# A change to a kernel

A Trainium2 kernel in raw Bass. Each change is traced through the code before it is run; then its result is given, and at the end why.

## The inputs

From the reference program:

~~~python
D_MODEL = 1024
BATCH = 1
SEQ = 1024
DEPTH = 2
DEC_BATCH = 8
DEC_SEQ = 16
PAST_LEN = 2048
CHUNK = 64
N_MIXERS = 2
N_CONV_LAYERS = (DEPTH + 1) // 2
N_HGRN_LAYERS = DEPTH // 2
CONV_K = 31
HG_HEADS = 8
HG_DK = D_MODEL // HG_HEADS
HG_DV = D_MODEL // HG_HEADS
HG_BLOCK = 16
D_FF = 2816
FFN_K = 3
EPS = 1e-6
kernel_name = 'hybrid_conformer_hgrn2_stream_step'
_drawn_inputs = setup_inputs
def setup_inputs(seed: int = 0) -> dict:
    key = jax.random.key(seed)
    ks = iter(jax.random.split(key, 32))
    def nrm(shape, scale):
        return jax.random.normal(next(ks), shape, jnp.float32) * scale
    D, F = D_MODEL, D_FF
    NC, NH = N_CONV_LAYERS, N_HGRN_LAYERS
    return {
        'x_prompt': nrm((BATCH, SEQ, D), 1.0),
        'x_sample': nrm((DEC_BATCH, DEC_SEQ, D), 1.0),
        'cache_conv': nrm((NC, DEC_BATCH, CONV_K - 1, D), 0.5),
        'state_hgrn': nrm((NH, DEC_BATCH, HG_HEADS, HG_DK, HG_DV), 0.5),
        'cache_ffn': nrm((DEPTH, DEC_BATCH, FFN_K - 1, 2 * F), 1.0),
        'norm_mix_w': 1.0 + nrm((DEPTH, D), 0.02),
        'norm_ffn_w': 1.0 + nrm((DEPTH, D), 0.02),
        'norm_final_w': 1.0 + nrm((D,), 0.02),
        'cv_w_pw1': nrm((NC, D, 2 * D), D ** -0.5),
        'cv_b_pw1': nrm((NC, 2 * D), 0.02),
        'cv_w_dw': nrm((NC, CONV_K, D), CONV_K ** -0.5),
        'cv_b_dw': nrm((NC, D), 0.02),
        'cv_ln_g': 1.0 + nrm((NC, D), 0.02),
        'cv_ln_b': nrm((NC, D), 0.02),
        'cv_w_pw2': nrm((NC, D, D), D ** -0.5),
        'cv_b_pw2': nrm((NC, D), 0.02),
        'hg_w_in': nrm((NH, D, 4 * D), D ** -0.5),
        'hg_lb_logits': nrm((NH, D), 0.5),
        'hg_norm_w': 1.0 + nrm((NH, D), 0.02),
        'hg_w_o': nrm((NH, D, D), D ** -0.5),
        'ff_w_up': nrm((DEPTH, D, 2 * F), D ** -0.5),
        'ff_b_up': nrm((DEPTH, 2 * F), 0.02),
        'ff_w_dw': nrm((DEPTH, FFN_K, 2 * F), FFN_K ** -0.5),
        'ff_b_dw': nrm((DEPTH, 2 * F), 0.02),
        'ff_w_down': nrm((DEPTH, F, D), F ** -0.5),
        'ff_b_down': nrm((DEPTH, D), 0.02),
    }
def setup_inputs(seed=0):
    import zlib
    import numpy as np
    out = dict(_drawn_inputs(seed))
    spreads = {}
    factors = {'norm_final_w': 8.2,
     'cv_ln_g': 2.974,
     'cv_ln_b': 3.327,
     'hg_norm_w': 22.359,
     'cv_b_pw2': 2.715,
     'ff_b_dw': 3.55,
     'ff_b_down': 2.781}
    for name, (base, spread) in spreads.items():
        noise = np.random.default_rng([zlib.crc32(name.encode()), seed]).standard_normal(out[name].shape)
        drawn = base * np.exp(spread * noise) if base else spread * noise
        out[name] = __import__('jax').numpy.asarray(drawn.astype(out[name].dtype))
    for name, factor in factors.items():
        out[name] = (out[name] * factor).astype(out[name].dtype)
    return out
~~~

## The kernel

This version passes the check below. Parts that the changes do not touch are left out, as marked.

~~~python
from contextlib import ExitStack
import concourse.bass as bass
from concourse import mybir
ALU = mybir.AluOpType
ACT = mybir.ActivationFunctionType
F32 = mybir.dt.float32
F32R = mybir.dt.float32r
U8 = mybir.dt.uint8
P = 128
D = 1024
SEQ = 1024
NB, NS = 8, 16
T = SEQ + NB * NS
KD = D // P
CONV_K = 31
HIST = CONV_K - 1
FF = 2816
FT = FF // P
FGROUPS = FT // 2
HEADS = 8
EPS = 1e-6
NCH = 3
CW = T // NCH
LAST_PROMPT = SEQ - 2 * CW
TCH = T // P
PCH = SEQ // P
FFN_UNITS = 2 * FT + FT
FFN_TILES = 2 * FT + FGROUPS * KD
HG_UNITS, HG_TILES = 5, 26
# ... lines 30 to 32 left out
U_HG = U_F0 + FFN_UNITS
U_F1 = U_HG + HG_UNITS * HEADS
UNITS = U_F1 + FFN_UNITS
T_PW1 = 0
T_LN = T_PW1 + 2 * KD
T_PW2 = T_LN + 2
T_F0 = T_PW2 + KD
T_HG = T_F0 + FFN_TILES
T_F1 = T_HG + HG_TILES * HEADS
TILES = T_F1 + FFN_TILES
M_N0, M_F0, M_HG = 0, 3, 6
M_F1 = M_HG + 3 + HEADS
M_FIN = M_F1 + 3
P_N0, P_LN, P_F0, P_HG, P_F1 = (KD * n for n in range(5))
Q_N0, Q_F0, Q_HG, Q_F1, Q_FIN = (KD * n for n in range(5))
(C_MIX0, C_MIX1, C_FFN0, C_FFN1, C_FIN, C_BA, C_BG, C_BDW, C_LNG, C_LNB, C_BPW2, C_BD0, C_BD1,
 C_LB, C_HGN) = range(15)
NPAR = 15
# ... lines 51 to 56 stand in the diff
    def inc(self, ins):
        self.n += 1
        return ins.then_inc(self.sem, 1)
    def now(self):
        return self.n + self.i * self.per if self.per else self.n
    def enter(self, i, per):
        self.i, self.per, self.start = i, per, self.n
    def leave(self, times):
        assert self.n - self.start == self.per, (self.n - self.start, self.per)
        self.n = self.start + self.per * times
        self.i = self.per = 0
def build(nc, d_w, d_x, d_par, d_taps, d_ffp, d_fhist, d_chist, d_state, d_const, d_mask,
          o_y, o_convp, o_convs, o_hgp, o_hgs, o_ffn):
    with ExitStack() as ctx:
        def sb(name, shape, dt=F32):
            return ctx.enter_context(nc.sbuf_tensor(name, shape, dt))
        def sem(name):
            return ctx.enter_context(nc.semaphore(name))
        X = sb("X", [P, KD, T])
# ... lines 76 to 78 left out
        WH = sb("WH", [P, 2, 1024], F32R)
        WL = sb("WL", [P, 2, 1024], F32R)
        GH = sb("GH", [P, 2, T], F32R)
        GL = sb("GL", [P, 2, T], F32R)
        RSTD = sb("RSTD", [P, T])
        PAR = sb("PAR", [P, NPAR, KD])
        CONST = sb("CONST", [P, 2 * P + NB])
        IDENT = CONST[:, 0:P]
        ONES = CONST[:, P:2 * P]
        ROWM = CONST[:, 2 * P:2 * P + NB]
        SMALL = sb("SMALL", [P, 2 + 2 * KD + TCH])
# ... lines 90 to 92 left out
        R9 = SMALL[:, 1 + 2 * KD:1 + 2 * KD + TCH]
# ... lines 94 to 96 left out
        at = [0]
# ... lines 98 to 110 left out
        at[0] = 0
        EXT = 2 + SEQ + NB * (2 + NS)
        CE = EXT - 2
        SQ = cut(2, T)
        ACC = cut(T)
        at[0] = 0
# ... lines 117 to 124 left out
        at[0] = 0
        QF = cut(T)
        KR = cut(T)
        FG = cut(T)
        TOT = cut(T)
        GATE = cut(T)
        VK = cut(TCH, P)
        VT = cut(TCH, P)
        SC = cut(TCH, P)
        ST = cut(PCH, P)
        SIN = cut(NB, P)
# ... lines 136 to 142 stand in the diff
        def ps(n):
            return PS[:, (n % 2) * NCH:(n % 2 + 1) * NCH, 0:CW]
        def ps_bank(n, c):
            return PS[:, (n % 2) * NCH + c, 0:CW]
        def pieces(v):
            return v.rearrange("p (c w) -> p c w", c=NCH)
        def ps_prompt(n):
            return (PS[:, (n % 2) * NCH:(n % 2) * NCH + 2, 0:CW], ps_bank(n, 2)[:, 0:LAST_PROMPT])
        def ps_streams(n):
            return ps_bank(n, 2)[:, LAST_PROMPT:CW].rearrange("p (b s) -> p b s", b=NB)
        raw_ld = [sem("raw_ld0"), sem("raw_ld1")]
        w_hi = sem("w_hi")
        w_split = sem("w_split")
        ps_full = sem("ps_full")
        ps_free = [sem("ps_free0"), sem("ps_free1")]
        mb_full = sem("mb_full")
        mb_free = sem("mb_free")
# ... lines 160 to 165 left out
        state_in, state_out = sem("state_in"), sem("state_out")
# ... lines 167 to 185 left out
        ca_done = sem("ca_done")
        silu_done = sem("silu_done")
        g_rdy = sem("g_rdy")
        g_hi = sem("g_hi")
# ... lines 190 to 195 stand in the diff
        y_rdy = sem("y_rdy")
        def third(k):
            return slice(k * CW, (k + 1) * CW)
        def lin(i, per, c):
            return i * per + c if per else c
        def full(eng, n, i=0, per=0):
            eng.wait_ge(ps_full, lin(i, per, n + 1))
        def emptied(eng, n, i=0, per=0):
            eng.wait_ge(ps_free[n % 2], lin(i, per // 2, n // 2 + 1))
        def unit_tile(u):
            def ffn(x, t0):
                if x == 0:
                    return t0
                j, k = divmod(x - 1, 6)
                ups = 3 if j == FGROUPS - 1 else 4
                return t0 + 1 + 12 * j + (k if k < ups else ups + 3 + 4 * (k - ups))
            if u < U_PW2:
                return T_PW1 + u
            if u < U_F0:
                return T_PW2 + u - U_PW2
# ... lines 216 to 223 stand in the diff
        def _(sp):
            def load(u, s):
                sp.dma_start(WRAW[:, s, :], d_w[u]).then_inc(raw_ld[s], 16)
            sp.dma_start(X[:, 0, :], d_x[0]).then_inc(x_in[0], 16)
# ... lines 228 to 231 left out
            with sp.Fori(1, UNITS // 2) as i:
                for s in range(2):
                    sp.wait_ge(w_split, i * 2 + (s - 1))
# ... lines 235 to 237 left out
        def _(pool):
            def split(u, i=0, per=0, used=None):
                s = u % 2
                pool.wait_ge(raw_ld[s], lin(i, 8 * per, 16 * (u // 2 + 1)))
                if used is None and u >= 2:
                    used = (unit_tile(u - 2) + 1, 0)
                if used is not None:
                    pool.wait_ge(ps_full, lin(i, used[1], used[0]))
                one = WRAW[:, s, 0:1]
                nc.gpsimd.tensor_tensor(PAD, one, one, ALU.mult)
                nc.gpsimd.tensor_copy(WH[:, s, :], WRAW[:, s, :]).then_inc(w_hi, 1)
                pool.wait_ge(w_hi, lin(i, per, u + 1))
                nc.gpsimd.tensor_tensor(WL[:, s, :], WRAW[:, s, :], WH[:, s, :].bitcast(F32),
                                        ALU.subtract).then_inc(w_split, 1)
            def squares(q0):
                for m in range(KD):
# ... lines 254 to 256 left out
                    else:
                        pool.wait_ge(sq_add, q0 + m)
                        nc.gpsimd.tensor_tensor(ACC, ACC, SQ[:, m % 2, :], ALU.add).then_inc(sq_add, 1)
            def loop(first, times, u, per_u, per_t):
                with pool.Fori(first, times) as i:
                    for k in range(per_u):
                        v = u + k + per_u * first
                        before = unit_tile(v - 2) + 1 - per_t * first
                        assert unit_tile(v - 2 + per_u) + 1 - per_t * (first + 1) == before
                        split(u + k, i, per_u, (before, per_t))
            def ffn(u0, q0):
# ... lines 268 to 273 left out
                for u in range(u0 + 1 + 6 * (FGROUPS - 1), u0 + FFN_UNITS):
                    split(u)
            split(0)
            split(1)
            squares(Q_N0)
            loop(1, KD, U_PW1, 2, 2)
            for u in range(U_PW2, U_F0):
                split(u)
            ffn(U_F0, Q_F0)
# ... lines 283 to 291 stand in the diff
        def _(pe):
            def free_slot(n, i=0, per=0):
                if per or n >= 2:
                    pe.wait_ge(ps_free[n % 2], lin(i, per // 2, n // 2))
            def product(n, parts, lows=None):
                last = len(parts) - 1
                for k, (wh, wl, xh, xl) in enumerate(parts):
                    if lows is not None:
                        pe.wait_ge(x_lo, lows + k + 1)
                    for q, (w, x) in enumerate(((wh, xh), (wh, xl), (wl, xh))):
                        for c in range(NCH):
                            ins = nc.tensor.matmul(ps_bank(n, c), w, x[:, third(c)],
                                                   start=(k == 0 and q == 0), stop=(k == last and q == 2))
                return ins
            def big(n, u, i=0, per_n=0, per_u=0, lows=None):
                pe.wait_ge(w_split, lin(i, per_u, u + 1))
                free_slot(n, i, per_n)
                s = u % 2
                parts = [(WH[:, s, k * P:(k + 1) * P], WL[:, s, k * P:(k + 1) * P],
                          XH[:, k, :], XL[:, k, :]) for k in range(KD)]
                product(n, parts, lows).then_inc(ps_full, 1)
            def stats(m0, q0):
                pe.wait_ge(sq_add, q0 + KD)
                for c in range(NCH):
                    if m0 + c >= 2:
                        pe.wait_ge(mb_free, m0 + c - 1)
                    nc.tensor.matmul(MB[:, (m0 + c) % 2, 0:CW], ONES, ACC[:, third(c)],
                                     start=True, stop=True).then_inc(mb_full, 1)
            def ffn(t0, u0, m0, q0, p0, g0):
                def down(n, u, j, per_n, per_u, gates, per_g):
                    pe.wait_ge(g_lo, lin(j, per_g, gates))
                    for m in range(KD):
# ... lines 324 to 328 left out
                        product(n + m, [(WH[:, v % 2, a + k * P:a + (k + 1) * P],
                                         WL[:, v % 2, a + k * P:a + (k + 1) * P],
                                         GH[:, k, :], GL[:, k, :]) for k in range(2)]).then_inc(ps_full, 1)
# ... lines 332 to 349 left out
            for k in range(KD):
                pe.wait_ge(conv_done, k + 1)
                for c in range(NCH):
                    ins = nc.tensor.matmul(ps_bank(T_LN, c), ONES, X[:, k, third(c)],
                                           start=(k == 0), stop=(k == KD - 1))
            ins.then_inc(ps_full, 1)
            free_slot(T_LN + 1)
            for k in range(KD):
                pe.wait_ge(ysq_rdy, k + 1)
                for c in range(NCH):
                    ins = nc.tensor.matmul(ps_bank(T_LN + 1, c), ONES, SQ[:, k % 2, third(c)],
                                           start=(k == 0), stop=(k == KD - 1))
                ins.then_inc(ysq_used if k < KD - 1 else ps_full, 1)
# ... lines 363 to 420 stand in the diff
                for c in range(TCH):
# ... lines 422 to 444 stand in the diff
        def _(act):
            A = nc.scalar.activation
            ac = Count(av)
            def split_x(q0, p0, gain, source, late=None):
                def high(m):
                    A(XH[:, m, :], X[:, m, :], ACT.Identity, scale=PAR[:, gain, m:m + 1]).then_inc(x_hi, 1)
                for m in range(KD):
# ... lines 452 to 456 left out
                    A(SQ[:, m % 2, :], X[:, m, :], ACT.Square).then_inc(sq_rdy, 1)
# ... lines 458 to 461 left out
            def rms(m0):
                for c in range(NCH):
                    act.wait_ge(mb_full, m0 + c + 1)
                    A(RSTD[:, third(c)], MB[:, (m0 + c) % 2, 0:CW], ACT.Sqrt, bias=EPSC, scale=1.0 / D
                      ).then_inc(mb_free, 1)
            act.dma_start(PAR[:], d_par).then_inc(const_in, 16)
# ... lines 468 to 470 left out
            A(OMLB, LB, ACT.Exp).then_inc(lb_exp, 1)
# ... lines 472 to 508 left out
            def ffn(layer, t0, m0, q0, p0, gain, g0, late=None):
# ... lines 510 to 515 left out
                def tap(n, slot, half, i, per_n, per_s, gates, per_g):
                    emptied(act, n, i, per_n)
                    act.wait_ge(g_rdy, lin(i, per_g, gates)) if per_g or gates else None
                    at = bass.ds(lin(i, per_s, slot), 1) if per_s else slice(slot, slot + 1)
# ... lines 520 to 529 left out
                def high(f, i, per, done, per_t):
                    act.wait_ge(g_rdy, lin(i, per, f + 1))
                    act.wait_ge(ps_full, lin(i, per_t, done))
                    A(GH[:, (f - g0) % 2, :], GT, ACT.Copy).then_inc(g_hi, 1)
# ... lines 534 to 551 left out
                with act.Fori(0, FGROUPS - 1) as j:
                    ac.enter(j, 4)
                    group(j, False)
                    ac.leave(FGROUPS - 1)
                group(FGROUPS - 1, True)
                act.wait_ge(av, ac.now())
                act.dma_start(o_ffn[layer], UOUT).then_inc(ffn_out, 16)
            ffn(0, T_F0, M_F0, Q_F0, P_F0, C_FFN0, 0, late=T_F0 - 1)
            split_x(Q_HG, P_HG, C_MIX1, x_final(T_HG))
# ... lines 561 to 593 stand in the diff
            rms(M_FIN)
            for m in range(KD):
                act.wait_ge(y_rdy, m + 1)
# ... lines 597 to 600 left out
        def _(dve):
            V = nc.vector
            dc = Count(dv)
            def mine():
                dve.wait_ge(dv, dc.now())
            V.memset(EPSC, EPS).then_inc(eps_rdy, 1)
            dve.wait_ge(const_in, 32)
            V.tensor_tensor(LB, PAR[:, C_LB, :], PAR[:, C_LB, :], ALU.subtract).then_inc(lb_in, 1)
# ... lines 609 to 616 left out
            def low(p0, gain, m):
                dve.wait_ge(x_hi, p0 + m + 1)
                V.scalar_tensor_tensor(out=XL[:, m, :], in0=X[:, m, :], scalar=PAR[:, gain, m:m + 1],
                                       in1=XH[:, m, :].bitcast(F32), op0=ALU.mult, op1=ALU.subtract
                                       ).then_inc(x_lo, 1)
            def rstd(m0):
                for c in range(NCH):
                    dve.wait_ge(mb_free, m0 + c + 1)
                    dc.inc(V.reciprocal(RSTD[:, third(c)], RSTD[:, third(c)]))
                mine()
            def scaled(n, dst, free=True):
                ins = V.tensor_tensor(pieces(dst), ps(n), pieces(RSTD[:]), ALU.mult)
                return ins.then_inc(ps_free[n % 2], 1) if free else ins
# ... lines 630 to 686 left out
            def add(n, m, bias=None, i=0, per=0):
                full(dve, n, i, per)
                if bias is None:
                    ins = V.tensor_tensor(pieces(X[:, m, :]), ps(n), pieces(X[:, m, :]), ALU.add)
                else:
                    ins = V.scalar_tensor_tensor(out=pieces(X[:, m, :]), in0=ps(n), scalar=PAR[:, bias, m:m + 1],
                                                 in1=pieces(X[:, m, :]), op0=ALU.add, op1=ALU.add)
                ins.then_inc(ps_free[n % 2], 1)
# ... lines 695 to 781 left out
            tot, at = {}, 0
# ... lines 783 to 785 left out
            def blocks(l):
                if l == 0:
                    return FG.rearrange("p (b h) -> p b h", h=2)
                a, w = tot[l]
                return TOT[:, a:a + w].rearrange("p (b h) -> p b h", h=2)
            rstd(M_HG)
            dve.wait_ge(ffn_out, 16)
            dve.wait_ge(mask_in, 16)
            dc.inc(V.memset(SC, 0.0))
# ... lines 795 to 856 stand in the diff
                        mine()
                        ins = V.scalar_tensor_tensor(out=ST[:, c, :], in0=ST[:, c - 1, :],
                                                     scalar=TOT[:, a + c:a + c + 1], in1=new,
# ... lines 860 to 899 stand in the diff
                V.scalar_tensor_tensor(out=X[:, m, :], in0=X[:, m, :], scalar=PAR[:, C_FIN, m:m + 1],
                                       in1=RSTD[:], op0=ALU.mult, op1=ALU.mult).then_inc(y_rdy, 1)
def kernel(x_prompt, x_sample, cache_conv, state_hgrn, cache_ffn,
# ... lines 903 to 909 left out
    def tiles(w):
# ... lines 911 to 918 left out
    stream = []
# ... lines 920 to 922 left out
    def ffn_units(layer):
        up = units(arr(ff_w_up)[layer])
        down = tiles(arr(ff_w_down)[layer])
        out = [up[0]]
        for j in range(FGROUPS):
            out += [up[FT + 2 * j], up[2 * j + 1], up[FT + 2 * j + 1]]
            if j < FGROUPS - 1:
                out.append(up[2 * j + 2])
            two = down[:, :, 2 * j:2 * j + 2, :]
            for half in range(2):
                out.append(two[4 * half:4 * half + 4].transpose(1, 0, 2, 3).reshape(P, 1024))
        return out
    stream += ffn_units(0)
    w_in, w_o = units(arr(hg_w_in)[0]), tiles(arr(hg_w_o)[0])
    for h in range(HEADS):
        stream += [w_in[k * HEADS + h] for k in range(4)]
        stream.append(w_o[:, :, h, :].transpose(1, 0, 2).reshape(P, 1024))
    stream += ffn_units(1)
    assert len(stream) == UNITS
    x = np.concatenate([arr(x_prompt)[0], arr(x_sample).reshape(NB * NS, D)])
    x = x.T.reshape(KD, P, T)
    vecs = [arr(norm_mix_w)[0], arr(norm_mix_w)[1], arr(norm_ffn_w)[0], arr(norm_ffn_w)[1], arr(norm_final_w),
            arr(cv_b_pw1)[0, :D], arr(cv_b_pw1)[0, D:], arr(cv_b_dw)[0], arr(cv_ln_g)[0], arr(cv_ln_b)[0],
# ... lines 946 to 948 left out
    order = np.arange(2 * FT).reshape(2, FT).T.reshape(-1)
    ffp = np.stack([arr(ff_w_dw)[:, 0], arr(ff_w_dw)[:, 1], arr(ff_w_dw)[:, 2], arr(ff_b_up), arr(ff_b_dw)], 1)
    ffp = channels(ffp)[..., order].transpose(0, 2, 3, 1)
# ... lines 952 to 960 left out
    mask = np.stack(masks, 1)
    nc = bacc.Bacc("TRN2", target_bir_lowering=False, num_devices=1)
    arrays, args = {}, []
    ins = {"w": np.stack(stream), "x": x, "par": par, "taps": taps, "ffp": ffp, "fhist": fhist, "chist": chist,
           "state": state, "const": const.astype(np.float32), "mask": mask.astype(np.float32)}
    for name, a in ins.items():
        a = np.ascontiguousarray(a)
        arrays["in_" + name] = a
        args.append(nc.dram_tensor("in_" + name, a.shape, mybir.dt.from_np(a.dtype), kind="ExternalInput").ap())
    outs = {"y": [KD, P, T], "convp": [P, KD, HIST], "convs": [KD, P, NB, HIST], "hgp": [HEADS, P, P],
            "hgs": [HEADS, P, NB, P], "ffn": [2, P, 2 * FT, 2 + 2 * NB]}
    for name, shape in outs.items():
        args.append(nc.dram_tensor("out_" + name, shape, F32, kind="ExternalOutput").ap())
# ... lines 974 to 984 left out
~~~

## The check

Each version is built for the chip and then run in the instruction-level simulator with its race detector on. The run must end, and the outputs must be finite and agree with the reference within bounds. A version can fail by a data race, a semaphore race, a deadlock, NaN or inf, wrong values, a read of memory that it has not written, or a refusal by the build. The simulator fills memory that was never written with NaN and refuses most reads of bytes that still belong to an earlier tile.

## Change 1, to the kernel above

~~~diff
--- before.py
+++ after.py
@@ -51,6 +51,19 @@
 FW0, FW1, FW2, FBU, FBD = range(5)
 LEVELS = 8
 STREAM_LEVELS = 5
+def hg_tiles(prev=True, following=True):
+    order = ["L0", "V"] + ["RB"] * prev + ["G"] + ["W0"] * prev + ["VT"]
+    for l in range(1, LEVELS):
+        order += [f"L{l}"] + [f"W{l}"] * prev
+    order += ["KT"] + ["F"] * following + ["DS", "NS"] + ["Q"] * following + ["O"]
+    return {name: k for k, name in enumerate(order)}
+HG_HEAD0 = 2 + len(hg_tiles(prev=False))
+def hg_start(h):
+    return T_HG + (2 if h == 0 else HG_HEAD0 + HG_TILES * (h - 1))
+def hg_unit(h, what):
+    if h == 0:
+        return U_HG + 2 + "VGFQ".index(what)
+    return U_HG + 6 + HG_UNITS * (h - 1) + "VGWFQ".index(what)
 class Count:
     def __init__(self, sem):
         self.sem, self.n, self.i, self.per = sem, 0, 0, 0
@@ -136,7 +149,8 @@
         VM = cut(NB, P)
         MASKW = cut(LEVELS * CW // 4)
         MASK = MASKW.bitcast(U8).rearrange("p (l c) -> p l c", l=LEVELS)
-        OB, OSQ = FG, KR
+        OB = VT.rearrange("p c t -> p (c t)")
+        OSQ = VK.rearrange("p c t -> p (c t)")
         OSQT = OSQ.rearrange("p (c t) -> p c t", c=TCH)
         PS = ctx.enter_context(nc.psum_tensor("PS", [P, 2 * NCH, 512], F32))
         MB = ctx.enter_context(nc.psum_tensor("MB", [P, 2, 512], F32))
@@ -190,6 +204,7 @@
         g_lo = sem("g_lo")
         f_sig = sem("f_sig")
         gate_silu = sem("gate_silu")
+        vm_rdy = sem("vm_rdy")
         kq = sem("kq")
         osq_rdy = sem("osq_rdy")
         dg_rdy = sem("dg_rdy")
@@ -216,8 +231,16 @@
             if u < U_HG:
                 return ffn(u - U_F0, T_F0)
             if u < U_F1:
-                h, k = divmod(u - U_HG, HG_UNITS)
-                return T_HG + HG_TILES * h + (k if k < 4 else HG_TILES - 1)
+                u -= U_HG
+                if u < 2:
+                    return T_HG + u
+                if u < 6:
+                    return hg_start(0) + hg_tiles(prev=False)["VGFQ"[u - 2]]
+                if u == HG_UNITS * HEADS - 1:
+                    return T_F1 - 1
+                h, k = divmod(u - 6, HG_UNITS)
+                tiles = hg_tiles(following=h + 1 < HEADS - 1)
+                return hg_start(h + 1) + tiles[("V", "G", f"W{KD - 1}", "F", "Q")[k]]
             return ffn(u - U_F1, T_F1)
         block = ctx.enter_context(nc.Block())
         @block.sync
@@ -283,9 +306,11 @@
             split(U_HG)
             squares(Q_HG)
             split(U_HG + 1)
-            for u in range(U_HG + 2, U_HG + 2 * HG_UNITS):
+            for u in range(U_HG + 2, U_HG + 6):
                 split(u)
-            loop(1, HEADS // 2, U_HG, 2 * HG_UNITS, 2 * HG_TILES)
+            loop(0, (HEADS - 2) // 2, U_HG + 6, 2 * HG_UNITS, 2 * HG_TILES)
+            for u in range(U_F1 - 4, U_F1):
+                split(u)
             ffn(U_F1, Q_F1)
             squares(Q_FIN)
         @block.tensor
@@ -363,58 +388,23 @@
             for m in range(KD):
                 big(T_PW2 + m, U_PW2 + m, lows=P_LN if m == 0 else None)
             ffn(T_F0, U_F0, M_F0, Q_F0, P_F0, 0)
-            def head(t, u, h, i, per):
-                n, v, pn, pu = t + h * HG_TILES, u + h * HG_UNITS, per * HG_TILES, per * HG_UNITS
-                def big_h(k):
-                    big(n + k, v + k, i, pn, pu, lows=P_HG if lows and k == 0 else None)
-                lows = not per and h == 0
-                big_h(0)
-                if lows:
-                    stats(M_HG, Q_HG)
-                for k in range(1, 4):
-                    big_h(k)
-                def chunks(n, c):
-                    return ps_bank(n, c // 3)[:, (c % 3) * P:(c % 3 + 1) * P]
-                emptied(pe, n + 2, i, pn)
-                free_slot(n + 4, i, pn)
+            def chunks(n, c):
+                return ps_bank(n, c // 3)[:, (c % 3) * P:(c % 3 + 1) * P]
+            def spread(n, h, i=0, per=0):
+                pe.wait_ge(dg_rdy, lin(i, per, h + 1))
+                free_slot(n, i, per * HG_TILES)
                 for c in range(TCH):
-                    ins = nc.tensor.transpose(chunks(n + 4, c), VK[:, c, :], IDENT)
+                    ins = nc.tensor.matmul(chunks(n, c), ONES, OSQT[:, c, :], start=True, stop=True)
                 ins.then_inc(ps_full, 1)
-                for l in range(LEVELS):
-                    pe.wait_ge(kq, lin(i, per * (LEVELS + 1), h * (LEVELS + 1) + l + 1))
-                    free_slot(n + 5 + l, i, pn)
-                    for c in range(TCH if l < STREAM_LEVELS else PCH):
-                        a = slice(c * P, (c + 1) * P)
-                        ins = nc.tensor.matmul(chunks(n + 5 + l, c), KR[:, a], QF[:, a], start=True, stop=True)
-                    ins.then_inc(ps_full, 1)
-                pe.wait_ge(kq, lin(i, per * (LEVELS + 1), (h + 1) * (LEVELS + 1)))
-                free_slot(n + 13, i, pn)
-                for c in range(TCH):
-                    ins = nc.tensor.transpose(chunks(n + 13, c), KR[:, c * P:(c + 1) * P], IDENT)
-                ins.then_inc(ps_full, 1)
-                emptied(pe, n + 13, i, pn)
-                free_slot(n + 14, i, pn)
-                for c in range(PCH):
-                    ins = nc.tensor.matmul(chunks(n + 14, c), VK[:, c, :], VT[:, c, :], start=True, stop=True)
-                ins.then_inc(ps_full, 1)
-                emptied(pe, n + 14, i, pn)
-                free_slot(n + 15, i, pn)
-                for c in range(TCH):
-                    nc.tensor.matmul(chunks(n + 15, c), VT[:, c, :], SC[:, c, :], start=True, stop=c in (0, PCH))
-                    if 0 < c < PCH:
-                        nc.tensor.matmul(chunks(n + 15, c), ST[:, c - 1, :], QF[:, c * P:(c + 1) * P],
-                                         start=False, stop=True)
-                pe.wait_ge(state_in, lin(i, 16 * per, 16 * (h + 1)))
-                for b in range(NB):
-                    a = PCH * P + b * NS
-                    ins = nc.tensor.matmul(chunks(n + 15, PCH)[:, b * NS:(b + 1) * NS], SIN[:, b, :],
-                                           QF[:, a:a + NS], start=False, stop=True, skip_group_check=True)
-                ins.then_inc(ps_full, 1)
-                free_slot(n + 16, i, pn)
-                for c, w in enumerate((3, 3, 2)):
-                    ins = nc.tensor.matmul(ps_bank(n + 16, c)[:, 0:w * P], VK[:, PCH, :],
-                                           VM[:, 3 * c:3 * c + w, :], start=True, stop=True)
-                ins.then_inc(ps_full, 1)
+            def output(n, u, m, h, i=0, per=0):
+                if m == 0:
+                    pe.wait_ge(w_split, lin(i, per * HG_UNITS, u + 1))
+                    pe.wait_ge(g_lo, lin(i, per, FT + h + 1))
+                free_slot(n, i, per * HG_TILES)
+                s = u % 2
+                product(n, [(WH[:, s, m * P:(m + 1) * P], WL[:, s, m * P:(m + 1) * P],
+                             GH[:, h % 2, :], GL[:, h % 2, :])]).then_inc(ps_full, 1)
+            def sums(h, i=0, per=0):
                 m = M_HG + 3 + h
                 pe.wait_ge(osq_rdy, lin(i, per, h + 1))
                 pe.wait_ge(mb_free, lin(i, per, m - 1))
@@ -422,23 +412,88 @@
                     ins = nc.tensor.matmul(MB[:, m % 2, c:c + 1], OSQT[:, c, :], ONES[:, 0:1],
                                            start=True, stop=True)
                 ins.then_inc(mb_full, 1)
-                pe.wait_ge(dg_rdy, lin(i, per, h + 1))
-                free_slot(n + 17, i, pn)
+            def block_of(h, i=0, per=0):
+                prev, following = h > 0, per or h < HEADS - 1
+                at = hg_tiles(prev, following)
+                n0, pn, pu = hg_start(h), per * HG_TILES, per * HG_UNITS
+                def proj(what):
+                    big(n0 + at[what], hg_unit(h, what), i, pn, pu)
+                def scores(l):
+                    if l == 0 and not prev:
+                        emptied(pe, n0 - 1)
+                    pe.wait_ge(kq, lin(i, per * (LEVELS + 1), h * (LEVELS + 1) + l + 1))
+                    n = n0 + at[f"L{l}"]
+                    free_slot(n, i, pn)
+                    for c in range(TCH if l < STREAM_LEVELS else PCH):
+                        a = slice(c * P, (c + 1) * P)
+                        ins = nc.tensor.matmul(chunks(n, c), KR[:, a], QF[:, a], start=True, stop=True)
+                    ins.then_inc(ps_full, 1)
+                def turn(n, src):
+                    free_slot(n, i, pn)
+                    for c in range(TCH):
+                        ins = nc.tensor.transpose(chunks(n, c), src(c), IDENT)
+                    ins.then_inc(ps_full, 1)
+                scores(0)
+                if prev:
+                    sums(h - 1, i, per)
+                proj("V")
+                if prev:
+                    spread(n0 + at["RB"], h - 1, i, per)
+                proj("G")
+                if prev:
+                    output(n0 + at["W0"], hg_unit(h, "W"), 0, h - 1, i, per)
+                emptied(pe, n0 + at["G" if prev else "V"], i, pn)
+                turn(n0 + at["VT"], lambda c: VK[:, c, :])
+                for l in range(1, LEVELS):
+                    scores(l)
+                    if prev:
+                        output(n0 + at[f"W{l}"], hg_unit(h, "W"), l, h - 1, i, per)
+                pe.wait_ge(kq, lin(i, per * (LEVELS + 1), (h + 1) * (LEVELS + 1)))
+                turn(n0 + at["KT"], lambda c: KR[:, c * P:(c + 1) * P])
+                if following:
+                    proj("F")
+                emptied(pe, n0 + at["KT"], i, pn)
+                n = n0 + at["DS"]
+                free_slot(n, i, pn)
+                for c in range(PCH):
+                    ins = nc.tensor.matmul(chunks(n, c), VK[:, c, :], VT[:, c, :], start=True, stop=True)
+                ins.then_inc(ps_full, 1)
+                pe.wait_ge(vm_rdy, lin(i, per, h + 1))
+                n = n0 + at["NS"]
+                free_slot(n, i, pn)
+                for c, w in enumerate((3, 3, 2)):
+                    ins = nc.tensor.matmul(ps_bank(n, c)[:, 0:w * P], VK[:, PCH, :],
+                                           VM[:, 3 * c:3 * c + w, :], start=True, stop=True)
+                ins.then_inc(ps_full, 1)
+                if following:
+                    proj("Q")
+                else:
+                    emptied(pe, n0 + at["DS"])
+                n = n0 + at["O"]
+                free_slot(n, i, pn)
                 for c in range(TCH):
-                    ins = nc.tensor.matmul(chunks(n + 17, c), ONES, OSQT[:, c, :], start=True, stop=True)
+                    nc.tensor.matmul(chunks(n, c), VT[:, c, :], SC[:, c, :], start=True, stop=c in (0, PCH))
+                    if 0 < c < PCH:
+                        nc.tensor.matmul(chunks(n, c), ST[:, c - 1, :], QF[:, c * P:(c + 1) * P],
+                                         start=False, stop=True)
+                pe.wait_ge(state_in, lin(i, 16 * per, 16 * (h + 1)))
+                for b in range(NB):
+                    a = PCH * P + b * NS
+                    ins = nc.tensor.matmul(chunks(n, PCH)[:, b * NS:(b + 1) * NS], SIN[:, b, :],
+                                           QF[:, a:a + NS], start=False, stop=True, skip_group_check=True)
                 ins.then_inc(ps_full, 1)
-                pe.wait_ge(w_split, lin(i, pu, v + 5))
-                pe.wait_ge(g_lo, lin(i, per, FT + h + 1))
-                for m in range(KD):
-                    free_slot(n + 18 + m, i, pn)
-                    s = (v + 4) % 2
-                    product(n + 18 + m, [(WH[:, s, m * P:(m + 1) * P], WL[:, s, m * P:(m + 1) * P],
-                                          GH[:, h, :], GL[:, h, :])]).then_inc(ps_full, 1)
-            head(T_HG, U_HG, 0, 0, 0)
-            head(T_HG, U_HG, 1, 0, 0)
-            with pe.Fori(1, HEADS // 2) as i:
-                for h in range(2):
-                    head(T_HG, U_HG, h, i, 2)
+            big(T_HG, U_HG, lows=P_HG)
+            stats(M_HG, Q_HG)
+            big(T_HG + 1, U_HG + 1)
+            block_of(0)
+            with pe.Fori(0, (HEADS - 2) // 2) as i:
+                for h in range(1, 3):
+                    block_of(h, i, 2)
+            block_of(HEADS - 1)
+            sums(HEADS - 1)
+            spread(T_F1 - KD - 1, HEADS - 1)
+            for m in range(KD):
+                output(T_F1 - KD + m, U_F1 - 1, m, HEADS - 1)
             ffn(T_F1, U_F1, M_F1, Q_F1, P_F1, FT + HEADS)
             stats(M_FIN, Q_FIN)
         @block.scalar
@@ -561,33 +616,53 @@
             rms(M_HG)
             act.dma_start(VM, d_mask).then_inc(mask_in, 16)
             act.wait_ge(ffn_out, 16)
-            def head(h, i, per):
-                n, pn = T_HG + h * HG_TILES, per * HG_TILES
-                act.dma_start(SIN, d_state[bass.ds(i * per + h, 1)].rearrange("a k b v -> (a k) b v")
+            def load_state(h, i=0, per=0):
+                act.dma_start(SIN, d_state[bass.ds(lin(i, per, h), 1)].rearrange("a k b v -> (a k) b v")
                               ).then_inc(state_in, 16)
-                emptied(act, n + 1, i, pn)
-                A(FG, FG, ACT.Sigmoid).then_inc(f_sig, 1)
-                emptied(act, n + 3, i, pn)
-                A(GATE, GATE, ACT.Silu).then_inc(gate_silu, 1)
-                for k, dst in ((4, VT), (13, VK)):
-                    full(act, n + k, i, pn)
-                    A(pieces(dst.rearrange("p c t -> p (c t)")), ps(n + k), ACT.Copy
-                      ).then_inc(ps_free[(n + k) % 2], 1)
-                full(act, n + 15, i, pn)
-                A(pieces(OSQ), ps(n + 15), ACT.Square).then_inc(osq_rdy, 1)
-                A(pieces(OB), ps(n + 15), ACT.Copy).then_inc(ps_free[(n + 15) % 2], 1)
+            def root(h, i=0, per=0):
                 act.wait_ge(mb_full, lin(i, per, M_HG + 3 + h + 1))
                 A(R9, MB[:, (M_HG + 3 + h) % 2, 0:TCH], ACT.Sqrt, bias=EPSC, scale=1.0 / P).then_inc(mb_free, 1)
-                emptied(act, n + 16, i, pn)
-                act.dma_start(o_hgp[bass.ds(i * per + h, 1)].rearrange("a k v -> (a k) v"), ST[:, PCH - 1, :]
+            def out_high(h, i=0, per=0):
+                act.wait_ge(g_rdy, lin(i, per, FT + h + 1))
+                A(GH[:, h % 2, :], OB, ACT.Copy).then_inc(g_hi, 1)
+            def block_of(h, i=0, per=0):
+                prev, following = h > 0, per or h < HEADS - 1
+                at, n0, pn = hg_tiles(prev, following), hg_start(h), per * HG_TILES
+                def tokens(what, dst):
+                    full(act, n0 + at[what], i, pn)
+                    A(pieces(dst.rearrange("p c t -> p (c t)")), ps(n0 + at[what]), ACT.Copy
+                      ).then_inc(ps_free[(n0 + at[what]) % 2], 1)
+                if prev:
+                    root(h - 1, i, per)
+                    out_high(h - 1, i, per)
+                emptied(act, n0 + at["G"], i, pn)
+                A(GATE, GATE, ACT.Silu).then_inc(gate_silu, 1)
+                tokens("VT", VT)
+                tokens("KT", VK)
+                if following:
+                    emptied(act, n0 + at["F"], i, pn)
+                    A(FG, FG, ACT.Sigmoid).then_inc(f_sig, 1)
+                emptied(act, n0 + at["NS"], i, pn)
+                act.dma_start(o_hgp[bass.ds(lin(i, per, h), 1)].rearrange("a k v -> (a k) v"), ST[:, PCH - 1, :]
                               ).then_inc(state_out, 16)
-                act.dma_start(o_hgs[bass.ds(i * per + h, 1)].rearrange("a k b v -> (a k) b v"), VM
+                act.dma_start(o_hgs[bass.ds(lin(i, per, h), 1)].rearrange("a k b v -> (a k) b v"), VM
                               ).then_inc(state_out, 16)
-                act.wait_ge(g_rdy, lin(i, per, FT + h + 1))
-                A(GH[:, h, :], OB, ACT.Copy).then_inc(g_hi, 1)
-            with act.Fori(0, HEADS // 2) as i:
-                for h in range(2):
-                    head(h, i, 2)
+                n = n0 + at["O"]
+                full(act, n, i, pn)
+                A(pieces(OSQ), ps(n), ACT.Square).then_inc(osq_rdy, 1)
+                A(pieces(OB), ps(n), ACT.Copy).then_inc(ps_free[n % 2], 1)
+                if following:
+                    load_state(h + 1, i, per)
+            load_state(0)
+            emptied(act, T_HG)
+            A(FG, FG, ACT.Sigmoid).then_inc(f_sig, 1)
+            block_of(0)
+            with act.Fori(0, (HEADS - 2) // 2) as i:
+                for h in range(1, 3):
+                    block_of(h, i, 2)
+            block_of(HEADS - 1)
+            root(HEADS - 1)
+            out_high(HEADS - 1)
             act.wait_ge(state_out, 32 * HEADS)
             ffn(1, T_F1, M_F1, Q_F1, P_F1, C_FFN1, FT + HEADS)
             split_x(Q_FIN, None, None, x_final(TILES))
@@ -795,62 +870,89 @@
             for c in range(NCH):
                 dc.inc(V.tensor_copy(MASK[:, :, c * P:(c + 1) * P], VM))
             mine()
-            HEAD_DV = 20
-            def head(h, i, per):
-                n, pn = T_HG + h * HG_TILES, per * HG_TILES
-                hh = bass.ds(i * per + h, 1)
-                full(dve, n, i, pn)
-                scaled(n, QF)
-                full(dve, n + 1, i, pn)
-                scaled(n + 1, FG)
+            def forget(n, h, i=0, per=0):
+                full(dve, n, i, per * HG_TILES)
+                scaled(n, FG)
+                hh = bass.ds(lin(i, per, h), 1)
                 dve.wait_ge(f_sig, lin(i, per, h + 1))
                 dc.inc(V.tensor_scalar(FG, FG, OMLB[:, hh], LB[:, hh], ALU.mult, ALU.add))
                 mine()
                 V.tensor_scalar(KR, FG, -1.0, 1.0, ALU.mult, ALU.add).then_inc(kq, 1)
-                full(dve, n + 2, i, pn)
-                scaled(n + 2, VK.rearrange("p c t -> p (c t)"))
+            def diagonals(h, i=0, per=0):
+                dve.wait_ge(mb_free, lin(i, per, M_HG + 3 + h + 1))
+                dc.inc(V.reciprocal(R9, R9))
+                mine()
+                V.tensor_tensor(OSQT, IDENT.rearrange("p (a t) -> p a t", a=1).broadcast_to([P, TCH, P]),
+                                R9.rearrange("p (c a) -> p c a", a=1).broadcast_to([P, TCH, P]), ALU.mult
+                                ).then_inc(dg_rdy, 1)
+            def gated(n, h, i=0, per=0):
+                V.tensor_tensor(pieces(OB), ps(n), pieces(OB), ALU.mult).then_inc(ps_free[n % 2], 1)
+                emptied(dve, n, i, per * HG_TILES)
+                dve.wait_ge(gate_silu, lin(i, per, h + 1))
+                V.scalar_tensor_tensor(out=OB, in0=OB, scalar=PAR[:, C_HGN, bass.ds(lin(i, per, h), 1)], in1=GATE,
+                                       op0=ALU.mult, op1=ALU.mult).then_inc(g_rdy, 1)
+                dve.wait_ge(g_hi, lin(i, per, FT + h + 1))
+                V.tensor_tensor(GL[:, h % 2, :], OB, GH[:, h % 2, :].bitcast(F32), ALU.subtract
+                                ).then_inc(g_lo, 1)
+            def block_of(h, i=0, per=0):
+                prev, following = h > 0, per or h < HEADS - 1
+                at, n0, pn = hg_tiles(prev, following), hg_start(h), per * HG_TILES
+                sc = pieces(SC.rearrange("p c t -> p (c t)"))
+                def pick(l):
+                    n, mask = n0 + at[f"L{l}"], MASK[:, l:l + 1, :]
+                    if l < STREAM_LEVELS:
+                        V.copy_predicated(sc, mask.broadcast_to([P, NCH, CW]), ps(n)).then_inc(ps_free[n % 2], 1)
+                    else:
+                        V.copy_predicated(sc[:, 0:2, :], mask.broadcast_to([P, 2, CW]), ps_prompt(n)[0])
+                        V.copy_predicated(sc[:, 2, 0:LAST_PROMPT], MASK[:, l, 0:LAST_PROMPT],
+                                          ps_prompt(n)[1]).then_inc(ps_free[n % 2], 1)
+                full(dve, n0 + at["L0"], i, pn)
+                V.tensor_tensor(QF, QF, FG, ALU.mult).then_inc(kq, 1)
+                pick(0)
+                if prev:
+                    diagonals(h - 1, i, per)
                 for l in range(1, LEVELS):
                     if l > 1:
                         mine()
                     b = blocks(l - 1)[:, 0:tot[l][1], :]
                     a, w = tot[l]
                     dc.inc(V.tensor_tensor(TOT[:, a:a + w], b[:, :, 0], b[:, :, 1], ALU.mult))
-                full(dve, n + 3, i, pn)
-                scaled(n + 3, GATE)
-                emptied(dve, n + 4, i, pn)
-                if per:
+                full(dve, n0 + at["RB" if prev else "V"], i, pn)
+                scaled(n0 + at["V"], OSQ)
+                if prev:
+                    gated(n0 + at["RB"], h - 1, i, per)
+                full(dve, n0 + at["G"], i, pn)
+                scaled(n0 + at["G"], GATE)
+                if prev:
+                    add(n0 + at["W0"], 0, None, i, pn)
+                for l in range(1, LEVELS):
+                    full(dve, n0 + at[f"L{l}"], i, pn)
+                    w, m = (T if l < STREAM_LEVELS else SEQ), 1 << (l - 1)
+                    kr = KR[:, 0:w].rearrange("p (b h m) -> p b h m", h=2, m=m)
+                    qf = QF[:, 0:w].rearrange("p (b h m) -> p b h m", h=2, m=m)
+                    b = blocks(l - 1)[:, 0:w >> l, :]
+                    if l == 1:
+                        mine()
+                    V.tensor_tensor(kr[:, :, 0, :], kr[:, :, 0, :],
+                                    b[:, :, 1:2].broadcast_to([P, w >> l, m]), ALU.mult)
+                    V.tensor_tensor(qf[:, :, 1, :], qf[:, :, 1, :],
+                                    b[:, :, 0:1].broadcast_to([P, w >> l, m]), ALU.mult).then_inc(kq, 1)
+                    emptied(dve, n0 + at[f"L{l - 1}"], i, pn)
+                    pick(l)
+                    if prev:
+                        add(n0 + at[f"W{l}"], l, None, i, pn)
+                emptied(dve, n0 + at["VT"], i, pn)
+                if prev:
                     dve.wait_ge(state_out, lin(i, 32 * per, 32 * h))
-                dc.inc(V.tensor_tensor(VM, VT[:, PCH:PCH + 1, :].broadcast_to([P, NB, P]),
-                                       ROWM.rearrange("p (b a) -> p b a", a=1).broadcast_to([P, NB, P]), ALU.mult))
-                for l in range(LEVELS):
-                    full(dve, n + 5 + l, i, pn)
-                    if l:
-                        emptied(dve, n + 4 + l, i, pn)
-                    if l == 0:
-                        V.tensor_tensor(QF, QF, FG, ALU.mult).then_inc(kq, 1)
-                    else:
-                        w, m = (T if l < STREAM_LEVELS else SEQ), 1 << (l - 1)
-                        kr = KR[:, 0:w].rearrange("p (b h m) -> p b h m", h=2, m=m)
-                        qf = QF[:, 0:w].rearrange("p (b h m) -> p b h m", h=2, m=m)
-                        b = blocks(l - 1)[:, 0:w >> l, :]
-                        mine() if l == 1 else None
-                        V.tensor_tensor(kr[:, :, 0, :], kr[:, :, 0, :],
-                                        b[:, :, 1:2].broadcast_to([P, w >> l, m]), ALU.mult)
-                        V.tensor_tensor(qf[:, :, 1, :], qf[:, :, 1, :],
-                                        b[:, :, 0:1].broadcast_to([P, w >> l, m]), ALU.mult).then_inc(kq, 1)
-                    sc = pieces(SC.rearrange("p c t -> p (c t)"))
-                    mask = MASK[:, l:l + 1, :]
-                    if l < STREAM_LEVELS:
-                        V.copy_predicated(sc, mask.broadcast_to([P, NCH, CW]), ps(n + 5 + l)
-                                          ).then_inc(ps_free[(n + 5 + l) % 2], 1)
-                    else:
-                        V.copy_predicated(sc[:, 0:2, :], mask.broadcast_to([P, 2, CW]), ps_prompt(n + 5 + l)[0])
-                        V.copy_predicated(sc[:, 2, 0:LAST_PROMPT], MASK[:, l, 0:LAST_PROMPT],
-                                          ps_prompt(n + 5 + l)[1]).then_inc(ps_free[(n + 5 + l) % 2], 1)
-                full(dve, n + 14, i, pn)
+                V.tensor_tensor(VM, VT[:, PCH:PCH + 1, :].broadcast_to([P, NB, P]),
+                                ROWM.rearrange("p (b a) -> p b a", a=1).broadcast_to([P, NB, P]), ALU.mult
+                                ).then_inc(vm_rdy, 1)
+                if following:
+                    forget(n0 + at["F"], h + 1, i, per)
+                full(dve, n0 + at["DS"], i, pn)
                 a, w = tot[LEVELS - 1]
                 for c in range(PCH):
-                    new = ps_bank(n + 14, c // 3)[:, (c % 3) * P:(c % 3 + 1) * P]
+                    new = ps_bank(n0 + at["DS"], c // 3)[:, (c % 3) * P:(c % 3 + 1) * P]
                     if c == 0:
                         ins = V.tensor_copy(ST[:, 0, :], new)
                     else:
@@ -860,40 +962,40 @@
                                                      op0=ALU.mult, op1=ALU.add)
                     if c < PCH - 1:
                         dc.inc(ins)
-                ins.then_inc(ps_free[(n + 14) % 2], 1)
-                full(dve, n + 16, i, pn)
+                ins.then_inc(ps_free[(n0 + at["DS"]) % 2], 1)
+                n = n0 + at["NS"]
+                full(dve, n, i, pn)
+                dve.wait_ge(state_in, lin(i, 16 * per, 16 * (h + 1)))
                 a, w = tot[STREAM_LEVELS - 1]
                 decay = TOT[:, a + w - NB:a + w].rearrange("p (b a) -> p b a", a=1)
                 dc.inc(V.tensor_tensor(VM, SIN, decay.broadcast_to([P, NB, P]), ALU.mult))
                 mine()
                 V.tensor_tensor(VM[:, 0:6, :].rearrange("p (c b) v -> p c (b v)", c=2),
-                                VM[:, 0:6, :].rearrange("p (c b) v -> p c (b v)", c=2), ps_prompt(n + 16)[0], ALU.add)
+                                VM[:, 0:6, :].rearrange("p (c b) v -> p c (b v)", c=2), ps_prompt(n)[0], ALU.add)
                 V.tensor_tensor(VM[:, 6:8, :].rearrange("p b v -> p (b v)"),
-                                VM[:, 6:8, :].rearrange("p b v -> p (b v)"), ps_prompt(n + 16)[1], ALU.add
-                                ).then_inc(ps_free[(n + 16) % 2], 1)
-                dve.wait_ge(mb_free, lin(i, per, M_HG + 3 + h + 1))
-                dc.inc(V.reciprocal(R9, R9))
-                mine()
-                V.tensor_tensor(OSQT, IDENT.rearrange("p (a t) -> p a t", a=1).broadcast_to([P, TCH, P]),
-                                R9.rearrange("p (c a) -> p c a", a=1).broadcast_to([P, TCH, P]), ALU.mult
-                                ).then_inc(dg_rdy, 1)
-                full(dve, n + 17, i, pn)
-                V.tensor_tensor(pieces(OB), ps(n + 17), pieces(OB), ALU.mult).then_inc(ps_free[(n + 17) % 2], 1)
-                emptied(dve, n + 17, i, pn)
-                dve.wait_ge(gate_silu, lin(i, per, h + 1))
-                V.scalar_tensor_tensor(out=OB, in0=OB, scalar=PAR[:, C_HGN, hh], in1=GATE,
-                                       op0=ALU.mult, op1=ALU.mult).then_inc(g_rdy, 1)
-                dve.wait_ge(g_hi, lin(i, per, FT + h + 1))
-                V.tensor_tensor(GL[:, h, :], OB, GH[:, h, :].bitcast(F32), ALU.subtract).then_inc(g_lo, 1)
-                for m in range(KD):
-                    add(n + 18 + m, m, None, i, pn)
-            with dve.Fori(0, HEADS // 2) as i:
-                dc.enter(i, 2 * (1 + 7 + 1 + 7 + 1 + 1))
-                for h in range(2):
-                    head(h, i, 2)
-                dc.leave(HEADS // 2)
+                                VM[:, 6:8, :].rearrange("p b v -> p (b v)"), ps_prompt(n)[1], ALU.add
+                                ).then_inc(ps_free[n % 2], 1)
+                if following:
+                    full(dve, n0 + at["O"], i, pn)
+                    scaled(n0 + at["Q"], QF)
+            forget(T_HG, 0)
+            full(dve, T_HG + 1)
+            scaled(T_HG + 1, QF)
+            block_of(0)
+            with dve.Fori(0, (HEADS - 2) // 2) as i:
+                dc.enter(i, 2 * (1 + 7 + 7 + 1 + 1))
+                for h in range(1, 3):
+                    block_of(h, i, 2)
+                dc.leave((HEADS - 2) // 2)
+            block_of(HEADS - 1)
+            diagonals(HEADS - 1)
+            full(dve, T_F1 - KD - 1)
+            gated(T_F1 - KD - 1, HEADS - 1)
             for m in range(KD):
-                low(P_F1, C_FFN1, m)
+                add(T_F1 - KD + m, m)
+                if m:
+                    low(P_F1, C_FFN1, m - 1)
+            low(P_F1, C_FFN1, KD - 1)
             ffn(1, T_F1, M_F1, FT + HEADS, C_BD1, None)
             rstd(M_FIN)
             for m in range(KD):
~~~

### Trace

1. Hunks in order.
 - Constants: `hg_tiles`, `hg_start` and `hg_unit` give new PSUM tile and weight unit numbers.
 - Aliases: `OB` moves from FG to VT, `OSQ` from KR to VK.
 - New semaphore `vm_rdy`; `unit_tile` is rewritten for the HG units.
 - Pool: six straight splits, `loop(0, 3, U_HG + 6, 10, 52)`, then four splits.
 - PE: head h-1's norm and output product are interleaved with head h; `GH[:, h % 2, :]`.
 - ACT: prologue `Sigmoid`, `root`, `out_high`, `load_state`, loop, tail.
 - DVE: `forget`, `diagonals`, `gated`, `block_of`, tail with `low` between adds.
 - No hunk falls in the host function `kernel`.

2. Tile count. A full block is L0 0, V 1, RB 2, G 3, W0 4, VT 5, L1 6, W1 7, ... L7 18, W7 19, KT 20, F 21, DS 22, NS 23, Q 24, O 25: 26 tiles. Head 0 has 17 (F 12, DS 13, NS 14, Q 15, O 16) and head 7 has 24. The sum 2 + 17 + 6·26 + 24 + 9 = 208 equals HG_TILES·HEADS, so `T_F1 - KD - 1` is relative tile 199, right after head 7's O. T_HG = 26 + 132 = 158, so head 0 starts at 160 and head 1 at 177.

3. Pool loop asserts, `unit_tile(v - 2 + per_u) + 1 - per_t * (first + 1) == before`. For k=0, v-2 = U_HG+4 gives 160+12 = 172; U_HG+14 gives head 2's F, 203+21 = 224, and 224-52 = 172. For k=1, 175 against 227-52. For k=2, V is 178 against 230-52. The rest are one block shape apart by two. The loop covers units 6 to 35 and the tail 36 to 39; `hg_unit(7, "V")` is 36, W is 38, and the last product uses 39. `raw_ld` rises 80 a trip, five loads per slot. Counts agree.

4. Does PE's L0 read QF before Q is copied? `kq` only says KR is ready. `free_slot` for L0 waits for tile n-2, which is Q (175 for head 1 at 177), and `scaled(n0 + at["Q"], QF)` supplies that increment. Head 0 uses `emptied(pe, n0 - 1)`. DVE overwrites QF only after `full(... at["O"])`. Closed both ways.

5. `kq` per head: one from `forget`, one from QF·FG, seven from levels, so nine. Scores(l) waits 9h+l+1, and KT waits 9(h+1). `forget` rewrites KR after full(F), and F follows KT on PE, so KT's read of KR is finished. FG's last reader, level 1, is earlier on DVE, and PE waits for its `kq` increment before F, so `full` of F covers that read too.

6. VT as OB. O's `ACT.Copy` into OB follows full(O); PE's DS and O reads are finished, and DVE's VM product was waited for through `vm_rdy` before NS. ACT's next write of VT follows full(VT). PE's W0 waits `g_lo` before VT, so GL's read of OB is over, and so is `out_high`'s, since DVE waits for its `g_hi` before GL. Does gated read OB before the copy? RB follows V on PE, and V's slot needs O freed, which is that copy's increment. In the tail, `root(7)` follows the copy on ACT's strict FIFO, and DVE waits for its `mb_free`.

7. VK as OSQ. Square writes it after DS and NS have read VK. `diagonals` writes after `mb_free`, hence after `sums`. `scaled(n0 + at["V"], OSQ)` waits for full(RB). PE's VT transpose waits `emptied` of G (offset 3, V's parity), so V is in place; KT's copy follows full(KT). Ordered throughout.

8. VM, ST, SIN. VM's first write in block h waits `state_out` 32h, covering both DMAs of head h-1; ST is rewritten after that point too. `load_state(h + 1)` follows emptied(NS) and full(O), the two readers of SIN. Full multiples of 16 are awaited, as the Trainium skill's DMA page requires. The decay product waits `state_in` 16(h+1).

9. Deadlock hunt, middle trip.
 - PE L0 needs Q freed, which DVE does after full(O); O needs only NS freed, not Q.
 - DVE pick(0), then `diagonals` waits for ACT root, which waits `sums`, which follows L0.
 - RB waits `dg_rdy`; V is freed after full(RB); G needs V freed. No cycle.
 - `gated` waits `g_hi`; ACT stands at `out_high`.
 - W_l is freed before L_{l+1} needs that parity.
 - NS needs `vm_rdy`, issued before `forget`, and `forget` needs `f_sig`, which ACT reaches after tokens KT.
 Each wait has an earlier producer.

10. DVE count: forget 1, diagonals 1, totals 7, DS 7, decay 1 = 17, matching `2 * (1 + 7 + 7 + 1 + 1)` for `leave`. MB indices keep M_HG+3+h. Each parity's tiles are refilled only after n-2 is freed, so `ps_free` increments of ACT and DVE stay ordered. GH has two slots and head 7 uses slot 1, as the removed code's last head did. The seams into FFN 1 depend partly on lines left out; the printed waits show nothing unordered.

11. Which weights does each unit hold? The host code, printed and not in the diff, reads `stream += [w_in[k * HEADS + h] for k in range(4)]`, then `stream.append(w_o[...])`. The removed device code sent units 0 to 3 of a head to QF, FG, VK and GATE, so the host order is q, f, v, g, o.
 Now `big(T_HG, U_HG, ...)` feeds `forget(T_HG, 0)`, which scales into FG: the forget gate receives q weights. `big(T_HG + 1, U_HG + 1)` feeds QF: the query receives f weights.
 Units 2 and 3 are still V and G of head 0. Unit 4, `hg_unit(0, "F")`, should be head 1's f, but the host holds head 0's w_o there, in another layout. Unit 5 should be head 1's Q and holds head 1's q by coincidence. Unit 6 should be head 1's V and holds head 1's f.

12. Does anything reorder it? SP loads `d_w[u]` in unit order, and `"w": np.stack(stream)` keeps host order. The host assertion checks only `len(stream) == UNITS`, which holds at 40 HG units. Nothing rejects the mix.

13. Could it become NaN? Sigmoid bounds FG before OMLB and LB, weights are finite, and `root` adds EPSC. Products of decays stay bounded. The results are finite but belong to another network: already head 0's decay, state and output differ grossly.

14. Weighing: the schedule, slots and aliases trace cleanly, with the residual risk in the left-out seams. The stale host weight order is certain on every schedule. The forecast is a run that ends with finite outputs, `hgp`, `hgs` and `y` among them, far from the reference.

Verdict before the run: it gives wrong values (chance of passing: 3 in 100).

### Result

The version deadlocked.

~~~text
DeadlockException: Deadlock detected!
simulate(): machine quiescent with 41 timeline(s) still parked — deadlock:
  core 0 I-3841: parked on SemWait { wait: SyncWait { sync_type: semaphore, id: 105, ant_name: Some("ps_free0"), wait_mode: sem_ge_reg, wait_value: None, wait_reg: Some("PE_tmp_3838") }, receive_overhead_ns: 29 }
  core 0 I-519: parked on SemWait { wait: SyncWait { sync_type: semaphore, id: 104, ant_name: Some("ps_full"), wait_mode: sem_ge_reg, wait_value: None, wait_reg: Some("Pool_tmp_516") }, receive_overhead_ns: 35 }
[cut]
~~~

## Trying a fix

The cut message parks PE on `ps_free0` and Pool on `ps_full`, both with loop registers. In the loop `following = per or h < HEADS - 1` is 2, so `["F"] * following` and `["Q"] * following` list each name twice: F becomes 22, DS 23, NS 24, Q 26, O 27. In head 1 (start 177) PE skips tile 198. DS, tile 200, wants `ps_free0` at 100, and only 99 even tiles were freed. DVE's `forget` wants `ps_full` 200 and finds 199; Pool, numbered with True, wants Q's 202. Step 2 counted one F. `hg_tiles` must make the flag a bool: one place serves all three engines. Step 11's stale host order would fail next; `stream` needs f, q, v, g, f, q, then v, g, o, f, q.

~~~diff
--- before.py
+++ after.py
@@ -56,4 +56,5 @@
     for l in range(1, LEVELS):
         order += [f"L{l}"] + [f"W{l}"] * prev
+    following = bool(following)
     order += ["KT"] + ["F"] * following + ["DS", "NS"] + ["Q"] * following + ["O"]
     return {name: k for k, name in enumerate(order)}
@@ -1037,7 +1038,12 @@
     stream += ffn_units(0)
     w_in, w_o = units(arr(hg_w_in)[0]), tiles(arr(hg_w_o)[0])
-    for h in range(HEADS):
-        stream += [w_in[k * HEADS + h] for k in range(4)]
-        stream.append(w_o[:, :, h, :].transpose(1, 0, 2).reshape(P, 1024))
+    stream += [w_in[k * HEADS] for k in (1, 0, 2, 3)]
+    stream += [w_in[k * HEADS + 1] for k in (1, 0)]
+    for h in range(1, HEADS):
+        stream += [w_in[k * HEADS + h] for k in (2, 3)]
+        stream.append(w_o[:, :, h - 1, :].transpose(1, 0, 2).reshape(P, 1024))
+        if h < HEADS - 1:
+            stream += [w_in[k * HEADS + h + 1] for k in (1, 0)]
+    stream.append(w_o[:, :, HEADS - 1, :].transpose(1, 0, 2).reshape(P, 1024))
     stream += ffn_units(1)
     assert len(stream) == UNITS
~~~

With a bool, a middle head has 26 consecutive tiles, which agrees with `HG_TILES`, `unit_tile` and every `ps_free` count. The new host stream has 6 + 6·5 + 4 = 40 units, so the length assertion holds, and each unit matches `hg_unit`. Code past head 1's DS has not run yet, so a race in the loop or at the seam into FFN 1, where lines are left out, could still show; the printed waits order both. Chance of passing: 83 in 100.

The patched version passed the check.

The pass confirms that the loop now runs to its end and that the outputs agree with the reference; the patched version was not run on a chip. Both hunks were tested together, but the second only reorders weights, on which no wait depends, so the end of the deadlock is the work of the first. The patch cures both faults, adds no wait and gives up nothing of the change. Another place for the first is `following` in the three `block_of` definitions, as `per > 0 or h < HEADS - 1`.

## Why change 1 failed

In Python, `or` returns the operand itself, and an integer times a list repeats the list. The removed `head` numbered tiles by fixed offsets, where no flag could shift them.

The second rule: a unit's number is only its place in `stream`, so the host must follow the device's order, as it did before the change.

The counts are the program's own, so a chip would hang too (not run).

The trace in hindsight. Step 2 is where it went wrong. It gave a full block as "F 21, DS 22, NS 23, Q 24, O 25" from the default `hg_tiles()`, without evaluating the arguments that `block_of(h, i, 2)` passes. With `per` equal to 2, the list has 28 entries.

Step 3 checked only Pool, whose `following=h + 1 < HEADS - 1` is a true boolean, and never set its F at 198 against PE's 199. Step 4's rule for L0 fails at head 2 too: head 1's Q would be 203, the number of head 2's L0. Step 9's "Each wait has an earlier producer" was asserted without numbers and is false: in head 1, PE's wait for DS counts tile 198, which is never issued. Its line on W_l and L_{l+1} fits only l = 0: from l = 1 on the two have opposite parities, and L_{l+1} needs the slot of L_l. Steps 6 and 10 rest on the same numbering: head 2's V is 204, but tile 202, two before it, is no head's O and is never issued. Step 14's "the schedule, slots and aliases trace cleanly", and its forecast of a run that ends, fall with them.

The stale weight order of step 11 is a real second fault by the code, but the hang comes before any output can be compared. The patched version rebuilds `stream` in the new order; no run showed that fault alone.

To carry over. When a flag multiplies a list or otherwise enters arithmetic, evaluate it at every call site, since `or` on an integer can return the integer. Then compare the resulting tile numbers between engines that number the same tiles, and, where waits count tiles by number, see that every number is issued exactly once.
